# A change to a kernel

A Trainium2 kernel in raw Bass for eight cores. Each change is traced through the code before it is run; then its result is given, and at the end why.

## The inputs

From the reference program:

~~~python
D_MODEL = 2048
BATCH = 4
SEQ = 4096
DEPTH = 2
GRID_W = 64
CTX_LEN = 256
HEAD_DIM = 128
AXIS_DIM = HEAD_DIM // 2
ATT_Q_HEADS = 12
ATT_KV_HEADS = 4
ATT_GROUPS = ATT_Q_HEADS // ATT_KV_HEADS
ATT_WIDTH = ATT_Q_HEADS * HEAD_DIM
KV_WIDTH = ATT_KV_HEADS * HEAD_DIM
AUX_WIDTH = D_MODEL - ATT_WIDTH
AUX_GROUPS = 4
AUX_GROUP_DIM = AUX_WIDTH // AUX_GROUPS
CONV_WIDTH = 3
POOL_WINDOWS = (2, 4, 8, 16)
WINDOW = 128
Q_BLOCK = 128
BAND = Q_BLOCK + 2 * WINDOW
ROPE_THETA = 10000.0
FFN_HIDDEN = -(-8 * D_MODEL // (3 * 256)) * 256
N_MOD = 6
EPS = 1e-6
NEG_INF = -1e30
ATT_SCALE = HEAD_DIM ** -0.5
IN_WIDTHS_AB = (ATT_WIDTH, KV_WIDTH, KV_WIDTH, AUX_WIDTH, AUX_WIDTH, AUX_WIDTH)
IN_WIDTHS_CD = (ATT_WIDTH, KV_WIDTH, KV_WIDTH, AUX_WIDTH)
kernel_name = "hybrid_prefix_dit_block"
def setup_inputs(seed: int = 0) -> dict:
    key = jax.random.key(seed)
    keys = iter(jax.random.split(key, 64))
    f32 = jnp.float32
    def nrm(shape, scale):
        return jax.random.normal(next(keys), shape, f32) * scale
    def gain(n):
        return jnp.ones((n,), f32) + nrm((n,), 0.02)
    d_in_ab = sum(IN_WIDTHS_AB)
    d_in_cd = sum(IN_WIDTHS_CD)
    inp = {}
    inp['x'] = nrm((BATCH, SEQ, D_MODEL), 1.0)
    inp['c'] = nrm((BATCH, D_MODEL), 1.0)
    inp['ctx'] = nrm((BATCH, CTX_LEN, D_MODEL), 1.0)
    inp['c_ctx'] = nrm((D_MODEL,), 1.0)
    inp['l0_norm1_g'] = gain(D_MODEL)
    inp['l0_w_mod'] = nrm((D_MODEL, N_MOD * D_MODEL), 0.5 * D_MODEL ** -0.5)
    inp['l0_b_mod'] = nrm((N_MOD * D_MODEL,), 0.02)
    inp['l0_w_in'] = nrm((D_MODEL, d_in_ab), D_MODEL ** -0.5)
    inp['l0_q_norm_g'] = gain(HEAD_DIM)
    inp['l0_k_norm_g'] = gain(HEAD_DIM)
    inp['l0_conv_w'] = nrm((CONV_WIDTH, AUX_WIDTH), CONV_WIDTH ** -0.5)
    inp['l0_w_out'] = nrm((D_MODEL, D_MODEL), D_MODEL ** -0.5)
    inp['l0_norm2_g'] = gain(D_MODEL)
    inp['l0_w_gate'] = nrm((D_MODEL, FFN_HIDDEN), D_MODEL ** -0.5)
    inp['l0_w_up'] = nrm((D_MODEL, FFN_HIDDEN), D_MODEL ** -0.5)
    inp['l0_w_down'] = nrm((FFN_HIDDEN, D_MODEL), FFN_HIDDEN ** -0.5)
    inp['l1_norm1_g'] = gain(D_MODEL)
    inp['l1_w_mod'] = nrm((D_MODEL, N_MOD * D_MODEL), 0.5 * D_MODEL ** -0.5)
    inp['l1_b_mod'] = nrm((N_MOD * D_MODEL,), 0.02)
    inp['l1_w_in'] = nrm((D_MODEL, d_in_cd), D_MODEL ** -0.5)
    inp['l1_q_norm_g'] = gain(HEAD_DIM)
    inp['l1_k_norm_g'] = gain(HEAD_DIM)
    inp['l1_sink'] = nrm((ATT_Q_HEADS,), 0.5)
    inp['l1_pool_w'] = nrm((AUX_GROUPS, AUX_GROUP_DIM, AUX_GROUP_DIM), AUX_GROUP_DIM ** -0.5)
    inp['l1_pool_scale'] = gain(AUX_WIDTH)
    inp['l1_w_out'] = nrm((D_MODEL, D_MODEL), D_MODEL ** -0.5)
    inp['l1_norm2_g'] = gain(D_MODEL)
    inp['l1_w_gate'] = nrm((D_MODEL, FFN_HIDDEN), D_MODEL ** -0.5)
    inp['l1_w_up'] = nrm((D_MODEL, FFN_HIDDEN), D_MODEL ** -0.5)
    inp['l1_w_down'] = nrm((FFN_HIDDEN, D_MODEL), FFN_HIDDEN ** -0.5)
    inp['final_norm_g'] = gain(D_MODEL)
    return inp
~~~

## The kernel

This version passes the check below. Parts that the changes do not touch are left out, as marked.

~~~python
# ... lines 1 to 3 stand in the diff
import concourse.mybir as mybir
from concourse.bass_utils import run_bass_kernel_spmd
F32 = mybir.dt.float32
BF16 = mybir.dt.bfloat16
AF = mybir.ActivationFunctionType
ALU = mybir.AluOpType
D = 2048
KD = 16
S = 4096
LC = 256
HD = 128
NQH = 12
NKV = 4
FF = 5632
EPS = 1e-6
ATT_SCALE = HD ** -0.5
NOWN = 2176
NT = NOWN + LC
NALL = S + LC
NKT = NALL // 128
XBLK = [(0, 512), (512, 512), (1024, 512), (1536, 512), (2048, 384),
        (2432, 512), (2944, 512), (3456, 512), (3968, 384)]
XPAD = [512, 512, 512, 512, 388, 512, 512, 512, 384]
QBLK = XBLK[:5]
# ... lines 28 to 37 left out
V_CONV = _o + 16
# ... lines 39 to 41 left out
V_SEL = _o + 76
# ... lines 43 to 49 left out
class Slot:
    __slots__ = ("name", "w", "rs", "const", "lo", "hi", "over", "wt", "ws")
    def __init__(self, name):
# ... lines 53 to 56 left out
        self.lo = self.hi = None
        self.over = []
        self.wt = -1
        self.ws = None
class Sched:
    def __init__(self, nc):
        self.nc = nc
        self.q = {e: [] for e in ("pe", "act", "dve", "pool", "sp")}
# ... lines 65 to 72 left out
    def _wait(self, eng, tok):
# ... lines 74 to 79 left out
        if self.waited[eng].get(k, 0) >= val:
# ... lines 81 to 83 left out
    def _deps(self, eng, reads, writes):
        for s in reads:
            for o in s.over:
                assert o.wt <= s.wt, ("stale read", s.name, o.name)
            self._wait(eng, s.w)
            if s.ws:
                for tok in s.ws.values():
                    self._wait(eng, tok)
        for s in writes:
            if s.ws is not None:
# ... lines 94 to 98 left out
    def _mark(self, tok, reads, writes):
# ... lines 100 to 104 left out
        for s in writes:
            if s.ws is not None:
                s.ws[id(sem)] = tok
# ... lines 108 to 111 left out
    def late(self, q, out, in_, key, reads, writes, n=24):
        if not self.plan:
            self.held.append((self.nop + n, (q, out, in_, key, reads, writes)))
# ... lines 115 to 131 left out
    def op(self, eng, fn, reads=(), writes=()):
        if self.plan:
            return
        self.nop += 1
        self._flush(reads, writes)
        self._deps(eng, reads, writes)
        self.ecnt[eng] += 1
        tok = (self.esem[eng], self.ecnt[eng])
        self.q[eng].append(("op", fn, self.esem[eng]))
        self._mark(tok, reads, writes)
    def dma(self, q, out, in_, key, reads=(), writes=()):
# ... lines 143 to 146 left out
    def _dma(self, q, out, in_, key, reads=(), writes=()):
        if key not in self.dsem:
            self.dsem[key] = [self.nc.alloc_semaphore("ds_" + key), 0]
# ... lines 150 to 156 left out
    def finish(self):
        while self.held:
            self._dma(*self.held.popleft()[1])
        for o in self.esem:
            if self.ecnt[o] > 0:
                self._wait("sp", (self.esem[o], self.ecnt[o]))
        for ent in self.dsem.values():
            if ent[1]:
                self._wait("sp", (ent[0], ent[1]))
# ... lines 166 to 192 left out
class Side:
# ... lines 194 to 196 left out
    def add(self, gen):
        self.q.append(gen)
# ... lines 199 to 206 left out
    def drain(self):
        while self.step():
            pass
    def weave(self, main, rate, start=0.0):
        self.credit = -start
        for w in main:
            self.credit += rate * (1.0 if w is None else w)
# ... lines 214 to 219 left out
def build_program():
    nc = bass.Bass("TRN2", target_bir_lowering=False)
    sc = Sched(nc)
# ... lines 223 to 237 left out
    waux = din("w_aux", [4, 6, 128, 1024])
# ... lines 239 to 244 left out
    aux_d = dscr("aux", [4, 128, NT], BF16)
    u_d = dscr("ud", [128, 17, 512], BF16)
    hT_d = dscr("hT", [KD, 128, NT], F32)
    hn_d = dscr("hn", [KD, 128, NT], BF16)
    xn_d = dscr("xn1", [KD, 128, NT], BF16)
# ... lines 250 to 253 left out
    class Region:
        def __init__(self, at):
            self.at = at
        def take(self, name, words, parts=1):
            at = self.at
            self.at += words * parts
            assert self.at <= ARENA, (name, self.at)
            ss = []
            for i in range(parts):
                s = Slot(f"{name}{i}")
                s.lo, s.hi = at + i * words, at + (i + 1) * words
                for o in slots:
                    if o.lo < s.hi and s.lo < o.hi:
                        s.over.append(o)
                        o.over.append(s)
                ss.append(s)
            slots.extend(ss)
            return arena[:, at:at + words * parts], ss
    def bf(ap):
        return ap.bitcast(BF16)
    def v3(ap, a):
        return ap.rearrange("p (a b) -> p a b", a=a)
    R = Region(0)
    cb, (s_cb,) = R.take("cb", NCB // 2)
    cb = bf(cb)
    vecs, (s_vecs,) = R.take("vecs", NV)
    dvc, (s_dvc,) = R.take("dvc", 36)
    dvm, s_dvm = R.take("dvm", 32, 12)
    scvp, (s_scvp,) = R.take("scvp", 256)
    scvp = v3(bf(scvp), 16)
    mst, (s_mst,) = R.take("mst", 512)
    one32, (s_one32,) = R.take("one32", 128)
    NRING = 3
    ringa, s_ring = R.take("ring", 4096, NRING)
    ring = [bf(ringa[:, 4096 * i:4096 * (i + 1)]) for i in range(NRING)]
    s_quad = [[[[Slot(f"quad{i}{w}{a}{b}") for b in range(2)] for a in range(2)] for w in range(2)]
              for i in range(NRING)]
    BASE = R.at
    R = Region(BASE)
    xnA, s_xnA = [], []
    for b in range(5):
        a, (s_,) = R.take(f"xnA{b}", 16 * XPAD[b] // 2)
        xnA.append(v3(bf(a), 16))
        s_xnA.append(s_)
    p1 = R.at
    XG, s_XG = R.take("XG", 1024, 9)
    XG = [XG[:, 1024 * i:1024 * (i + 1)] for i in range(9)]
    p2 = R.at
    R2 = Region(p1)
    csA, s_csA = R2.take("csA", NT, 2)
    p3 = R2.at
    zb, (s_zall,) = R2.take("zb", 2440)
    gcS, s_gcS = R2.take("gcS", 512, 2)
# ... lines 307 to 312 stand in the diff
            a, s = R.take(pre + nm, w, k)
            o[nm] = [a[:, w * i:w * (i + 1)] for i in range(k)]
            if h:
                o[nm] = [bf(x) for x in o[nm]]
            o["s_" + nm] = s
        return o
    RA = Region(p2)
    TA = tset(RA, (("ko", 2, 256, 1), ("vb", 2, 256, 1), ("rs", 1, 512, 0), ("ta", 2, 512, 0), ("sqn", 5, 256, 1),
                   ("cs1", 4, 512, 0), ("tr", 1, 512, 0), ("tk", 2, 512, 0), ("t5", 1, 512, 0), ("sqh", 2, 256, 1),
                   ("kn", 2, 256, 1)))
    TX = tset(Region(p2 + 1024), (("tr", 1, 512, 0), ("tk", 1, 512, 0), ("ko", 2, 256, 1), ("kn", 1, 256, 1)), "x")
    TQ = {k: TA[k] + TX.get(k, []) for k in TA}
    TK = dict(TA, tk=TA["tk"] + [mst], s_tk=TA["s_tk"] + [s_mst])
    SQ = [list(TA["sqn"]), list(TA["s_sqn"])]
    at_ta = p2 + 256 * 4 + 512
    for i in range(4):
        a, s = Region(at_ta + 256 * i).take(f"sqx{i}", 256)
        SQ[0].append(bf(a))
        SQ[1] += s
    assert s[0].hi == at_ta + 1024 and TA["s_ta"][0].lo == at_ta and TA["s_ta"][1].hi == at_ta + 1024
    def place(off, name, words, parts=1, half=False):
        a, s = Region(BASE + off).take(name, words, parts)
        o = [a[:, words * i:words * (i + 1)] for i in range(parts)]
        return ([bf(x) for x in o] if half else o), s
    assert p1 - BASE == 19488 and p3 - BASE == 24352 and p2 - BASE == 28704
# ... lines 338 to 341 left out
    for i, off in ((0, 29216), (1, 4352)):
        a, s_qa[i] = Region(BASE + off).take(f"qa{i}_", 256, 16)
        qa[i] = v3(bf(a), 16)
    hnst, s_hnst = place(8448, "hnst", 1024, 2, True)
    hnst = [v3(x, 4) for x in hnst]
    a, s_Xb = Region(BASE + 10496).take("Xb", 512, 16)
    Xb = v3(a, 16)
    TBs = tset(Region(BASE + 24352), (("tA", 2, 512, 0), ("rs", 1, 512, 0), ("ta", 2, 512, 0), ("sq", 2, 512, 0),
# ... lines 350 to 355 left out
    a, s_Pw = Region(BASE + 33312).take("Pw", 256, 10)
    Pw = [bf(a[:, 1280 * i:1280 * (i + 1)]) for i in range(2)]
# ... lines 358 to 371 left out
    class FSet:
        def __init__(self, pre, T, hn, X, aT, S, tmp, hb, sqf):
            self.T, H = T, T // 2
            self.H = H
            def many(nm, w, offs, half=False):
                o, ss = [], []
                for i, off in enumerate(offs):
                    (x,), (y,) = place(off, f"{pre}{nm}{i}_", w, 1, half)
# ... lines 380 to 444 left out
    banks = [pairs[i // 2][:, (i % 2) * 512:(i % 2 + 1) * 512] for i in range(8)]
    s_bank = [Slot(f"bank{i}") for i in range(8)]
    s_dram = {}
    def sd(name):
        if name not in s_dram:
            s_dram[name] = Slot("d_" + name)
            s_dram[name].ws = {}
        return s_dram[name]
    class WStream:
# ... lines 454 to 473 left out
        def take(self, src, reads=()):
            if sc.plan:
                self.items.append((src, reads))
                return 0
            u = self.used
            self.used += 1
            self.pump()
            assert u < self.loaded, "ring too short for what is held"
            return self.slot.pop(u)
        def release(self, i):
            if sc.plan:
                return
            self.free.append(i)
            self.pump()
    ws = WStream()
    def w16(u, n=512):
        return ring[u][:, 0:16 * n].rearrange("p (k n) -> p k n", k=16)
    ones = cb[:, C_ONES:C_ONES + 128]
    rotm = cb[:, C_ROT:C_ROT + 128]
    def vcol(c, n=1):
        return vecs[:, c:c + n]
# ... lines 495 to 502 left out
    def mm(e, out, lhsT, rhs, start, stop):
        return e.matmul(out, lhsT=lhsT, rhs=rhs, start=start, stop=stop)
    def mod_gen(l, p, bk=7):
        for t in range(4):
            u = ws.take(W[l]["mod"][4 * p + t])
            wt = w16(u)
            wb = banks[bk]
            def f1(e, wt=wt, wb=wb):
                for kk in range(4):
                    for g in range(4):
                        k = 4 * kk + g
                        ins = mm(e, wb[32 * g:32 * g + 32, :], scvp[:, k, :], wt[:, k, :], kk == 0, kk == 3)
# ... lines 515 to 520 left out
            def f2(e, wb=wb):
                for cc in range(4):
                    ins = mm(e, wb[:, 2 * cc:2 * cc + 2], mst[:, 128 * cc:128 * cc + 128], vcol(V_SEL, 2), True, True)
# ... lines 524 to 569 left out
        for (lo, hi, j) in segs:
# ... lines 571 to 573 left out
    def apply2(l, pb_, c, segs, ta, s_ta, dst, s_dst, eng="act"):
        for (lo, hi, j) in segs:
# ... lines 576 to 619 left out
    def head_item(u, cc, T, src, s_src, c0, n, gcol, cs, s_cs, store, first=False, last=False, wsrc=None, post=None):
# ... lines 621 to 627 left out
        ko, s_ko = ix(T, "ko", h)
        t5, s_t5 = ix(T, "t5", h)
        def proj():
            pbk.append(next_bank())
            pb = pbk[0]
            if first:
                u[0] = ws.take(wsrc)
            wt = w16(u[0])
            def f(e):
                for k in range(KD):
                    ins = mm(e, banks[pb][:, 0:n], wt[:, k, cc * 128:cc * 128 + 128], src[:, k, c0:c0 + n],
                             k == 0, k == KD - 1)
                return ins
# ... lines 641 to 643 left out
        def s1():
            pb = pbk[0]
# ... lines 646 to 656 left out
        def s2b():
            pb = pbk[0]
# ... lines 659 to 679 left out
    def tok_item(u, T, src, s_src, c0, store, first=False, last=False, wsrc=None, post=None):
        v = vcount[0]
        vcount[0] += 1
        bk = []
        vb, s_vb = ix(T, "vb", v)
        def proj():
# ... lines 686 to 688 left out
            wt = w16(u[0])
            def f(e):
                for k in range(KD):
                    ins = mm(e, banks[bk[0]][:, :], src[:, k, c0:c0 + 128], wt[:, k, :], k == 0, k == KD - 1)
                return ins
# ... lines 694 to 721 left out
    def norm0_gen(i):
# ... lines 723 to 733 left out
        if i == 0:
            for c in range(KD):
                src, ss = xc(c)
                apply1(0, 1, c, segs0(b), src, ss, TA["rs"][0], TA["s_rs"][0], src, ss)
            for t in range(4):
                yield
                for c in range(4 * t, 4 * t + 4):
                    apply2(0, 0, c, segs0(b), *xc(c), xnA[tgt][:, c, :], s_xnA[tgt])
# ... lines 742 to 745 left out
        for c in range(KD + 1):
            if c < KD:
                src, ss = xc(c)
                apply1(0, 1, c, segs0(b), src, ss, TA["rs"][0], TA["s_rs"][0], *ix(TA, "ta", c))
            if c > 0:
                apply2(0, 0, c - 1, segs0(b), *ix(TA, "ta", c - 1), xnA[tgt][:, c - 1, :], s_xnA[tgt])
# ... lines 752 to 756 left out
    def load_csA():
        for t in range(2):
            sc.dma("sp", csA[:, NT * t:NT * (t + 1)], rope[t, :, 0:NT], key=f"csA{t}", writes=[s_csA[t]])
    def stage_a0(side):
# ... lines 761 to 776 left out
        for i, b in enumerate(order0):
            a, n = XBLK[b]
            tgt = i if b > 4 else b
            def pre(i=i):
                side.drain()
# ... lines 782 to 788 left out
            for h in range(NKV):
                it = head_item(uk, h, TK, xnA[tgt], [s_xnA[tgt]], 0, n, DC_QG + 1,
                               (cs[0][:, 0:n], cs[1][:, 0:n]), s_cs,
                               (kT_d[0][h, :, a:a + n], sd(f"kT0_{h}_{b}")),
# ... lines 793 to 798 left out
            for t in range(nt):
                vi.append(tok_item(uv, TA, xnA[tgt], [s_xnA[tgt]], t * 128, vstore(0, a // 128 + t),
# ... lines 801 to 803 left out
        side.drain()
        items = []
        for t in range(3):
            u = [0]
            for hh in range(4):
                for b in range(5):
                    a, n = QBLK[b]
                    h = 4 * t + hh
                    items.append(head_item(u, hh, TQ, xnA[b], [s_xnA[b]], 0, n, DC_QG,
                                           (csA[:, a:a + n], csA[:, NT + a:NT + a + n]), s_csA,
                                           (q_d[0][h, :, a:a + n], sd(f"q0_{b}")),
                                           first=(hh == 0 and b == 0), last=(hh == 3 and b == 4),
                                           wsrc=W[0]["win"][t]))
        nq = len(items)
        conv_items(items)
        for t in range(4):
            def keep(t=t):
                u = ws.take(W[1]["wout"][t])
                sc.dma("sp", wo_d[t], ring[u], key="wo1", reads=[s_ring[u]], writes=[sd(f"wo{t}")])
                ws.release(u)
            items[(12, 32, 52, nq + 7)[t]]["pre"] = keep
        items[nq + 6]["pre"] = lambda: stage_b0(side, 0)
# ... lines 826 to 838 stand in the diff
                    u[0] = ws.take(waux[c])
                    if c == 0:
                        sc.op("dve", lambda e: e.memset(zb[:, :], 0.0), writes=[s_zall])
                wt = w16(u[0], 384)
                o = (1, 2, 0)[which - 1] * 128 if which else 0
                def g(e):
                    for k in range(KD):
                        ins = mm(e, banks[bk[0]][:, 0:n], wt[:, k, o:o + 128], xnA[b][:, k, 0:n], k == 0, k == KD - 1)
                    return ins
                sc.op("pe", g, reads=[s_ring[u[0]], s_xnA[b]], writes=[s_bank[bk[0]]])
                if last:
# ... lines 850 to 856 stand in the diff
                gi = b % 2
                def A1():
                    sc.op("act", lambda e: e.activation(out=gcS[gi][:, 0:n], in_=banks[bk[0]][:, 0:n], func=AF.Copy),
                          reads=[s_bank[bk[0]]], writes=[s_gcS[gi]])
                items.append(dict(proj=f, s1=A1))
                f2, bk2, n2 = aproj(c, 2, b, False, False)
                def A2():
                    for (lo, hi, zc) in zcols(b):
                        sc.op("dve", lambda e, lo=lo, hi=hi, zc=zc: e.tensor_tensor(
                            out=zb[:, zc:zc + hi - lo], in0=banks[bk2[0]][:, lo:hi], in1=gcS[gi][:, lo:hi], op=ALU.mult),
# ... lines 867 to 899 stand in the diff
        i = 0
        while i < len(flat):
            g = [flat[i]]
            if gs == 2 and i + 1 < len(flat) and units[flat[i + 1][0]]["N"] == units[flat[i][0]]["N"]:
                g.append(flat[i + 1])
            groups.append(g)
            i += len(g)
        NG = len(groups)
        LA = len(S) // gs - 1
        LP = 1 if gs == 2 else 2
        first_g, last_g = {}, {}
        for gi, g in enumerate(groups):
            for ui, ti in g:
                first_g.setdefault(ui, gi)
                last_g[ui] = gi
# ... lines 915 to 922 left out
        cnt = [0, 0, 0]
        def nxt(k, bufs, sl):
            b = cnt[k] % len(bufs)
            cnt[k] += 1
# ... lines 927 to 968 left out
        def qk(gi):
            for k, (ui, ti) in enumerate(groups[gi]):
                un = units[ui]
                n = un["N"]
                out = banks[sb(gi, k)][:, 0:n]
                if un.get("a"):
                    out = out.rearrange("p (a b) -> p a b", a=un["a"])
                sc.op("pe", lambda e, un=un, ti=ti, out=out: mm(e, out, un["tiles"][ti][0], un["q"], True, True),
                      reads=un["kvs"] + un["qs"], writes=[s_bank[sb(gi, k)]])
# ... lines 978 to 994 left out
        def pv(gi):
            for k, (ui, ti) in enumerate(groups[gi]):
                un = units[ui]
                n = un["N"]
                ob = O[ui % 2]
                sc.op("pe", lambda e, un=un, ti=ti, k=k, n=n, ob=ob: mm(
                    e, banks[ob][:, 0:n], un["tiles"][ti][1], P(gi, k, n), ti == 0, ti == len(un["tiles"]) - 1),
                    reads=un["kvs"] + [s_P[gi % 4]], writes=[s_bank[ob]])
# ... lines 1003 to 1011 left out
        def fin(ui):
            un = units[ui]
# ... lines 1014 to 1037 left out
        for ui, un in enumerate(units):
# ... lines 1039 to 1064 left out
    def band_gen(units, S, O, DB):
        NU, LA = len(units), len(S) - 1
        def qk(si):
            un = units[si // 5]
            bk = S[si % len(S)]
            def f(e):
                for (k, lo, hi) in un["qk"][si % 5]:
                    ins = mm(e, banks[bk][:, lo:hi], k, un["q"][:, lo:hi], True, True)
                return ins
# ... lines 1074 to 1102 left out
        def pv(h, j):
            un = units[h]
# ... lines 1105 to 1107 left out
            def f(e):
                for (v, lo, hi) in un["pv"][k]:
                    ins = e.matmul(banks[ob][:, lo:hi], lhsT=v, rhs=p[:, lo:hi], start=j == 0, stop=j == 4,
                                   skip_group_check=True)
                return ins
# ... lines 1113 to 1121 left out
        def out(h):
            un = units[h]
# ... lines 1124 to 1128 left out
        for h, un in enumerate(units):
# ... lines 1130 to 1158 left out
    def load_qa(l, p, part=None):
        b = ORD[l][p]
        a, n = QBLK[b]
        i = (p + l) % 2
        qrd = [sd(f"q0_{b}")] if l == 0 else [sd(f"q1x_{t}_{si}") for t in range(2) for si, (x, y) in enumerate(SPL0[t])
                                              if a < TB[t][0] + y and TB[t][0] + x < a + n]
        for t in range(3 if part != 1 else 0):
            sc.dma("sp", qa[i][:, 4 * t:4 * t + 4, 0:n], q_d[l][4 * t:4 * t + 4, :, a:a + n].rearrange("h p n -> p h n"),
                   key=f"qa{i}{t}", reads=qrd, writes=s_qa[i][4 * t:4 * t + 4])
        if l == 0 and part != 0:
            sc.dma("sp", qa[i][:, 12:16, 0:n], aux_d[:, :, a:a + n].rearrange("h p n -> p h n"),
                   key=f"qa{i}3", reads=[sd(f"aux_{b}")], writes=s_qa[i][12:16])
# ... lines 1171 to 1173 left out
    def load_Xb(l, p, only=None):
        b = ORD[l][p]
        a, n = QBLK[b]
        for g in range(4) if only is None else (only,):
            if l == 0:
                src = xB[b][g].rearrange("p (c n) -> p c n", c=4)[:, :, 0:n]
                rd = []
            else:
                src = hT_d[4 * g:4 * g + 4, :, a:a + n].rearrange("c p n -> p c n")
                rd = hslots(a, n, "L0")
            sc.dma("sp", Xb[:, 4 * g:4 * g + 4, 0:n], src, key=f"Xb{g}", reads=rd, writes=s_Xb[4 * g:4 * g + 4])
# ... lines 1185 to 1191 left out
    def norm2_gen(l, p, nblk, cost=0.7, eng="act"):
        b = ORD[l][p]
        for c in range(KD + 1):
            if c < KD:
                apply1(l, 4, c, oseg(b), Xb[:, c, :], s_Xb[c], TBs["rs"][0], TBs["s_rs"][0], *ix(TBs, "ta", c))
            if c > 0:
                d = c - 1
                h = (d // 4) % 2
                apply2(l, 3, d, oseg(b), *ix(TBs, "ta", d), hnst[h][:, d % 4, :], s_hnst[h], eng)
                if d % 4 == 3:
                    hn_store(l, b, d)
            if p + 1 < nblk and c > 0 and c % 4 == 0:
                load_Xb(l, p + 1, c // 4 - 1)
            yield cost
    def wout_gen(l, p, nblk, F, prev, ahead=0, last=False, mid=None):
        b = ORD[l][p]
        a, n = QBLK[b]
# ... lines 1209 to 1214 left out
        def square(d):
# ... lines 1216 to 1219 left out
            else:
                sc.op("dve", lambda e: e.tensor_tensor(out=sq[:, 0:n], in0=Xb[:, d, 0:n], in1=Xb[:, d, 0:n],
                                                       op=ALU.mult), reads=[s_Xb[d]], writes=[s_sq])
        def add(d):
            if d > 0:
                sq, s_sq = ix(TBs, "sq", d)
                sc.op("dve", lambda e: e.tensor_tensor(out=acc[:, 0:n], in0=acc[:, 0:n], in1=sq[:, 0:n], op=ALU.add),
                      reads=[s_acc, s_sq], writes=[s_acc])
        for t in range(4):
            u = ws.take(W[0]["wout"][t]) if l == 0 else ws.take(wo_d[t], [sd(f"wo{t}")])
            wt = w16(u)
            for c in range(4):
                dch = 4 * t + c
                bk = F[dch % len(F)]
                if last and t == 0 and c == 0:
                    for c_ in range(4):
                        def f0(e, wt=wt, c=c_, bk=F[c_]):
                            for k in list(range(8)) + list(range(12, 16)):
                                ins = mm(e, banks[bk][:, 0:n], wt[:, k, c * 128:c * 128 + 128], qa[i][:, k, 0:n],
                                         k == 0, False)
                            return ins
                        sc.op("pe", f0, reads=[s_ring[u]] + s_qa[i][0:8] + s_qa[i][12:16], writes=[s_bank[F[c_]]])
# ... lines 1242 to 1245 left out
                for kq in range(4) if not (last and t == 0) else ():
                    def f(e, wt=wt, c=c, kq=kq, bk=bk):
                        for k in range(4 * kq, 4 * kq + 4):
                            ins = mm(e, banks[bk][:, 0:n], wt[:, k, c * 128:c * 128 + 128], qa[i][:, k, 0:n],
                                     k == 0, k == KD - 1)
                        return ins
                    sc.op("pe", f, reads=[s_ring[u]] + s_qa[i][4 * kq:4 * kq + 4], writes=[s_bank[bk]])
                    if kq == 0:
# ... lines 1254 to 1256 left out
                    if kq == 3 and dch > 0:
                        square(dch - 1)
                    if kq == 2 and dch > 1:
                        add(dch - 2)
                    if kq < 3:
                        yield 1.0
                if last and t == 0:
                    def f1(e, wt=wt, c=c, bk=bk):
                        for k in range(8, 12):
                            ins = mm(e, banks[bk][:, 0:n], wt[:, k, c * 128:c * 128 + 128], qa[i][:, k, 0:n],
                                     False, k == 11)
                        return ins
                    sc.op("pe", f1, reads=[s_ring[u]] + s_qa[i][8:12], writes=[s_bank[bk]])
# ... lines 1270 to 1273 left out
                if c == 3:
                    ws.release(u)
                for (lo, hi, j) in oseg(b):
                    sc.op("dve", lambda e, dch=dch, lo=lo, hi=hi, j=j, bk=bk: e.scalar_tensor_tensor(
                        out=Xb[:, dch, lo:hi], in0=banks[bk][:, lo:hi], scalar=mcol(l, j, 2, dch),
                        in1=Xb[:, dch, lo:hi], op0=ALU.mult, op1=ALU.add),
                        reads=[s_bank[bk], s_mod(l, 2), s_Xb[dch]], writes=[s_Xb[dch]])
                if c == 3:
                    sc.late("sp", hT_d[4 * t:4 * t + 4, :, a:a + n].rearrange("c p n -> p c n"),
                            Xb[:, 4 * t:4 * t + 4, 0:n], f"hs{t}", s_Xb[4 * t:4 * t + 4], [sd(f"hm{l}_{b}")], 60)
                yield 1.0 if len(F) > 1 else 1.3
        if p + 2 < nblk:
            load_qa(l, p + 2)
        square(KD - 1)
        yield 1.0 if l == 0 else 3.0
        add(KD - 2)
        add(KD - 1)
        yield 1.0 if l == 0 else 3.0
        bk = F[0]
        sc.op("pe", lambda e: mm(e, banks[bk][:, 0:n], one32[:, :], acc[:, 0:n], True, True),
              reads=[s_acc, s_one32], writes=[s_bank[bk]])
        rstd(n, bk, TBs["rs"][0][:, 0:n], TBs["s_rs"][0])
        yield 1.5
    def wout_last(side, l, p, nblk, prev):
# ... lines 1298 to 1304 stand in the diff
        side.add(norm2_gen(l, p, nblk, 2.0))
    def stage_b0(side, step=1):
        kvl = [(p, g) for p in range(5) for g in range(NKV)]
        def kv_load(k):
            if k >= len(kvl):
                return
            b, g = kvl[k]
            i = k % 2
            sc.dma("sp", kvb[i][:, 0:NALL], kT_d[0][g], key=f"kv{i}k",
                   reads=[sd(f"kT0_{g}_{x}") for x in range(9)], writes=[s_kvb[i]])
            sc.dma("sp", kvb[i][:, NALL:2 * NALL], v_d[0][g].rearrange("p t d -> p (t d)"), key=f"kv{i}v",
                   reads=[sd(f"v0_{t}") for t in range(NKT)] + [s_kvb[i]], writes=[s_kvb[i]])
        if step == 0:
            kv_load(0)
# ... lines 1319 to 1326 stand in the diff
            q, s_q = qa[p % 2], s_qa[p % 2]
            new = []
            for g in range(NKV):
                k = NKV * p + g
                kv = kvb[k % 2]
# ... lines 1332 to 1341 stand in the diff
                                        out=q[:, h, 0:n], outs=[s_q[h]], hook=hook if h == 3 * g else None))
                else:
                    sl = s_q[3 * g:3 * g + 3]
                    new.append(dict(q=q[:, 3 * g:3 * g + 3, 0:128], qs=sl, N=384, a=3, tiles=tiles, kvs=kvs,
                                    out=q[:, 3 * g:3 * g + 3, 0:128], outs=sl, hook=hook))
                    for h in range(3 * g, 3 * g + 3):
# ... lines 1348 to 1366 stand in the diff
                sc.dma("sp", dst[:, :, 0:256], kT_d[1][:, :, NOWN:NT].rearrange("g p n -> p g n"), key="kc1",
                       reads=[sd("kT1_1")], writes=[s_])
            else:
                sc.dma("sp", dst[:, :, :].rearrange("p g (t d) -> p g t d", t=2),
                       v_d[1][:, :, 17:19, :].rearrange("g p t d -> p g t d"), key="vc1",
                       reads=[sd("v1_17"), sd("v1_18")], writes=[s_])
        load_ub(0)
        kw_load(0)
        load_qa(1, 0)
    def win(b):
        j0 = 4 * b
        return j0, max(j0 - 1, 0), min(j0 + 4, 16)
    def load_ub(b):
        if b < 4:
            j0, lo, hi = win(b)
            sc.dma("sp", ub[:, 0:hi - lo + 1, :], u_d[:, lo:hi + 1, :], key="ub",
                   reads=[sd(f"u_{t}") for t in range(lo, hi + 1)], writes=[s_ub])
    def kw_load(b):
        if b < 4:
# ... lines 1386 to 1388 left out
            sc.dma("sp", kw[i][:, :, 0:128 * nb], kT_d[1][:, :, 128 * lo:128 * (hi + 1)].rearrange("g p n -> p g n"),
                   key=f"kw{i}", reads=[sd("kT1_0")] + ([sd("kT1_1")] if b > 1 else []), writes=[s_kw[i]])
            sc.dma("sp", vw[i][:, :, 0:128 * nb].rearrange("p g (t d) -> p g t d", d=128),
                   v_d[1][:, :, lo:hi + 1, :].rearrange("g p t d -> p g t d"), key=f"vw{i}",
                   reads=[sd(f"v1_{t}") for t in range(lo, hi + 1)], writes=[s_vw[i]])
    def stage_b1(side):
        def pool_gen(b, F=(6, 7)):
            j0, lo, hi = win(b)
            i = (b + 1) % 2
            for g in range(4):
                b0, b1 = F[g % 2], F[(g + 1) % 2]
                def f(e, g=g, b0=b0):
                    for qt in range(4):
                        jt = j0 + qt
                        rels = [r for r in (-1, 0, 1) if lo <= jt + r <= hi]
                        for ii, r in enumerate(rels):
                            wh = 3 if (jt == 0 and r == 0) else (r + 1)
                            bm = cb[:, C_BM + (g * 4 + wh) * 128:C_BM + (g * 4 + wh + 1) * 128]
                            ins = mm(e, banks[b0][:, qt * 128:(qt + 1) * 128],
                                     ub[:, jt + r - lo, g * 128:(g + 1) * 128], bm, ii == 0, ii == len(rels) - 1)
                    return ins
                sc.op("pe", f, reads=[s_ub, s_cb], writes=[s_bank[b0]])
                pi = g % 2
                sc.op("act", lambda e, pi=pi, b0=b0: e.activation(out=pls[pi][:, :], in_=banks[b0][:, :], func=AF.Copy),
                      reads=[s_bank[b0]], writes=[s_pls[pi]])
                yield
                sc.op("pe", lambda e, g=g, pi=pi, b1=b1: mm(e, banks[b1][:, :], cb[:, C_PW + g * 128:C_PW + (g + 1) * 128],
                                                     pls[pi][:, :], True, True),
                      reads=[s_pls[pi], s_cb], writes=[s_bank[b1]])
                sc.op("dve", lambda e, g=g, b1=b1: e.tensor_scalar(out=qa[i][:, 12 + g, :], in0=banks[b1][:, :],
                                                            scalar1=vcol(V_PSC + g), scalar2=None, op0=ALU.mult),
                      reads=[s_bank[b1], s_vecs], writes=[s_qa[i][12 + g]])
                yield 1.5
            load_ub(b + 1)
        load_Xb(1, 0)
        load_qa(1, 1)
        steps = [iter(())]
# ... lines 1426 to 1432 left out
        for b in range(4):
# ... lines 1434 to 1436 left out
            for h in range(NQH):
# ... lines 1438 to 1449 left out
                def begin(b=b):
                    side.drain()
                    if b > 1:
                        steps[0] = norm2_gen(1, b - 2, 4)
                    side.add(beside(pool_gen(b), steps[0], 7))
                def start(b=b):
                    kw_load(b + 1)
                    if b > 0:
                        side.add(wout_gen(1, b - 1, 4, (6, 7), steps[0]))
                units.append(dict(q=q[:, h, :], s_q=s_qa[1 - i][h], lo=0 if j0 else 128, qk=parts(kt, kc1),
                                  pv=parts(vt, vc1), kvs=[s_kc1, s_vc1, s_kw[i], s_vw[i]], sink=dcol(DC_SINKE + h),
                                  rate=(0.2, 1.4, 1.55, 1.55)[b], hooks=[(-3, begin), (6, start)] if h == 0 else []))
        side.weave(band_gen(units, (0, 1, 2), (3, 4), 5), 1.0)
        side.drain()
        wout_last(side, 1, 3, 4, norm2_gen(1, 2, 4))
# ... lines 1465 to 1496 left out
    def ffn_gen(l, tb, loads, after=None):
# ... lines 1498 to 1500 left out
        H, N = fs.H, fs.N
        hn, s_hn, X, s_X, S, s_S, tmp, s_tmp = fs.hn, fs.s_hn, fs.X, fs.s_X, fs.S, fs.s_S, fs.tmp, fs.s_tmp
# ... lines 1503 to 1535 left out
        def unit(u, wh, ui, f0, sums):
# ... lines 1537 to 1556 left out
            pb = [banks[i][:, 0:N] for i in (a, b, c)]
# ... lines 1558 to 1560 left out
            def prod(A, sA, B, sB, out, s_out, start):
                def f(e):
                    for k in range(8):
                        ins = e.matmul(out, lhsT=A[:, k, :], rhs=B[k], start=start and k == 0, stop=k == 7,
                                       skip_group_check=True)
                    return ins
                sc.op("pe", f, reads=[sA] + sB, writes=[s_out])
# ... lines 1568 to 1623 left out
                        def f():
                            if len(us_) < jj + 2:
                                us_.append(ws.take(W[l]["wgu"][half * 11 + jj + 1]))
                            ssum(us_[jj + 1], 0, m)
# ... lines 1628 to 1658 left out
        for half in range(2):
# ... lines 1660 to 1671 left out
            def add():
                if pend:
                    o, so, a, b = pend.pop(0)
                    sc.op("dve", lambda e: e.tensor_tensor(out=accf[:, a:b], in0=accf[:, a:b], in1=o, op=ALU.add),
                          reads=[s_accf, so], writes=[s_accf])
            for t in range(8):
                u = ws.take(W[l]["wd"][half * 8 + t])
                wt = ring[u][:, 0:5632].rearrange("p (f n) -> p f n", f=22)
                for c2 in range(2):
# ... lines 1681 to 1683 left out
                    for si, (a, b) in enumerate(spl):
                        bk = q[0] % 4
                        q[0] += 1
                        def f(e, a=a, b=b, bk=bk, c2=c2, wt=wt):
                            for f_ in range(22):
                                ins = mm(e, banks[bk][:, 0:b - a], wt[:, f_, c2 * 128:c2 * 128 + 128], aT[f_][:, a:b],
                                         f_ == 0, f_ == 21)
                            return ins
# ... lines 1692 to 1739 left out
        for si, (a, b) in enumerate(spl):
# ... lines 1741 to 1747 left out
            for t in range(8):
                u = ws.take(W[l]["wd"][8 + t])
                wt = ring[u][:, 0:5632].rearrange("p (f n) -> p f n", f=22)
                for c2 in range(2):
# ... lines 1752 to 1756 left out
                    def f(e, a=a, b=b, bk=bk, c2=c2, wt=wt):
                        for f_ in range(22):
                            ins = mm(e, banks[bk][:, 0:b - a], wt[:, f_, c2 * 128:c2 * 128 + 128], aT[f_][:, a:b],
                                     f_ == 0, f_ == 21)
                        return ins
# ... lines 1762 to 1797 left out
    def norm1_gen(tb):
# ... lines 1799 to 1802 left out
        for g in range(KD // w):
            for si, (a, b) in enumerate(SPL0[tb]):
                n = b - a
                segs = [(0, n, 0)]
                if tb == 1 and b > NOWN - c0:
                    m = max(NOWN - c0 - a, 0)
                    segs = ([(0, m, 0)] if m else []) + [(m, n, 1)]
# ... lines 1810 to 1812 left out
        cnt = [0]
        def compute(p, X, s_X):
            g, a, b, segs = p[3:]
# ... lines 1816 to 1849 left out
    def load_xn1(g):
        T = TB[0][1]
        sc.dma("sp", xn1[0][g], xn_d[2 * g:2 * g + 2, :, 0:T].rearrange("c p n -> p c n"),
               key=f"xn1{g}", reads=[sd(f"xn1_{g}")], writes=[s_xn1[0][g]])
    def a1_items(side, tb):
# ... lines 1855 to 1876 left out
        for which in range(2):
# ... lines 1878 to 1897 left out
        items[0]["pre"] = pre if tb == 0 else (lambda: (side.drain(), pre()))
# ... lines 1899 to 1901 left out
    def body():
        hcount[0] = vcount[0] = bcount[0] = 0
        side = Side()
# ... lines 1905 to 1910 left out
        side.drain()
# ... lines 1912 to 1915 left out
        side.drain()
# ... lines 1917 to 1920 left out
        side.drain()
        side.add(paced(final_gen(), 6.0))
        side.weave(ffn_gen(1, 1, {}), 1.0)
        side.drain()
    sc.plan = True
    body()
    sc.plan = False
# ... lines 1928 to 1998 left out
def _tiles(w, kp, n):
    w = np.asarray(w, np.float32)
    K, N = w.shape
# ... lines 2002 to 2021 left out
def kernel(**inp):
# ... lines 2023 to 2032 left out
    for core in range(8):
# ... lines 2034 to 2061 left out
        cw = np.asarray(inp["l0_conv_w"], f32)
        if mirror:
            cw = cw[::-1]
# ... lines 2065 to 2069 left out
        cv = np.zeros((128, 16, 2), f32)
# ... lines 2071 to 2084 left out
    for core in range(8):
# ... lines 2086 to 2092 left out
~~~

## The check

Each version is built for the chip and then run in the instruction-level simulator with its race detector on. The run must end, and the outputs must be finite and agree with the reference within bounds. A version can fail by a data race, a semaphore race, a deadlock, NaN or inf, wrong values, a read of memory that it has not written, or a refusal by the build. The simulator fills memory that was never written with NaN and refuses most reads of bytes that still belong to an earlier tile. The race detector takes semaphore waits and drains, with what follows from them, as order. Queue order serves between TensorE's matmuls and transposes, except in the row-tile case below; on another engine it does not order a compute instruction's write after an earlier compute instruction's read, whatever the distance. It also counts as data races, when nothing orders them, two engines on one PSUM bank and 32-partition quadrant, reads included; two matmuls from different row tiles of one tiling mode into one bank and quadrant; and two Pool instructions in which different Q7 cores both read or both write the same 16 partitions, the cores being counted from each operand's start partition. A wait on an engine's compute instruction covers its earlier compute instructions. Most reads of SBUF or PSUM bytes last written under another tensor's name are refused, padding included.

## Change 1, to the kernel above

~~~diff
--- before.py
+++ after.py
@@ -1,3 +1,4 @@
+import itertools
 import numpy as np
 from collections import deque
 import concourse.bass as bass
@@ -307,6 +308,12 @@
     gcS = [gcS[:, 512 * i:512 * i + 512] for i in range(2)]
     cvt, (s_cvt,) = R2.take("cvt", 512)
     assert R2.at <= p2
+    sv, (s_sv,) = Region(BASE + 28336).take("sv", 20)
+    (zb2, (s_zb2,)), (cvt2, (s_cvt2,)) = (Region(BASE + o).take(nm, w) for o, nm, w in
+                                          ((25376, "zb2", 1420), (27820, "cvt2", 512)))
+    gcB, s_gcB = Region(BASE + 26796).take("gcB", 512, 2)
+    koB, s_koB = Region(BASE + 28448).take("koB", 256, 2)
+    koB = [bf(koB[:, 256 * i:256 * (i + 1)]) for i in range(2)]
     def tset(R, spec, pre=""):
         o = {}
         for nm, k, w, h in spec:
@@ -826,13 +833,12 @@
         for _ in pipe(items):
             pass
     def conv_items(items):
-        zseg = {4: [(0, 128, 2049), (128, 384, 2179), (384, 385, 2177)]}
         cnt = [0, 0]
         u = [0]
         def aproj(c, which, b, first, last):
             bk = []
             cnt[0] += 1
-            n = QBLK[b][1] + (1 if b == 4 and which else 0)
+            n = 512
             def f():
                 bk.append(next_bank())
                 if first:
@@ -850,7 +856,7 @@
                     ws.release(u[0])
             return f, bk, n
         def zcols(b):
-            return zseg.get(b, [(0, 512, 1 + 512 * b)])
+            return [(0, 512, 1 + 512 * b)]
         for c in range(4):
             def gcu(b, c=c):
                 f, bk, n = aproj(c, 1, b, b == 0, False)
@@ -867,33 +873,95 @@
                             reads=[s_bank[bk2[0]], s_gcS[gi]], writes=[s_zall])
                 items.append(dict(proj=f2, s1=A2))
             def gb(b, c=c):
-                f, bk, n = aproj(c, 0, b, False, b == 4)
+                f, bk, n = aproj(c, 0, b, False, b == 1)
                 p = cnt[1]
                 cnt[1] += 1
                 a = QBLK[b][0]
                 def A():
-                    cw = V_CONV + 3 * c
-                    for (lo, hi, zc) in zcols(b)[:2]:
-                        m = hi - lo
-                        o = cvt[:, lo:hi]
-                        sc.op("dve", lambda e, o=o, zc=zc, m=m: e.tensor_scalar(
-                            out=o, in0=zb[:, zc:zc + m], scalar1=vcol(cw + 1), scalar2=None, op0=ALU.mult),
-                            reads=[s_zall, s_vecs], writes=[s_cvt])
-                        for d, w in ((-1, 0), (1, 2)):
-                            sc.op("dve", lambda e, o=o, zc=zc, m=m, d=d, w=w: e.scalar_tensor_tensor(
-                                out=o, in0=zb[:, zc + d:zc + d + m], scalar=vcol(cw + w), in1=o,
-                                op0=ALU.mult, op1=ALU.add), reads=[s_zall, s_vecs, s_cvt], writes=[s_cvt])
+                    m = 512 - 2 * b
+                    taps(zb, s_zall, 1 + 512 * b, m, c, cvt, s_cvt)
                     ko, sko = ix(TA, "ko", p)
-                    sc.op("dve", lambda e: e.tensor_tensor(out=ko[:, 0:n], in0=banks[bk[0]][:, 0:n], in1=cvt[:, 0:n],
+                    sc.op("dve", lambda e: e.tensor_tensor(out=ko[:, 0:m], in0=banks[bk[0]][:, 0:m], in1=cvt[:, 0:m],
                                                            op=ALU.mult),
                           reads=[s_bank[bk[0]], s_cvt], writes=[sko])
-                    sc.late("sp", aux_d[c, :, a:a + n], ko[:, 0:n], f"{sko.name}", [sko], [sd(f"aux_{b}")])
+                    if b == 1:
+                        sc.op("act", lambda e: e.activation(out=sv[:, 5 * c:5 * c + 2], in_=banks[bk[0]][:, 510:512],
+                                                            func=AF.Copy), reads=[s_bank[bk[0]]], writes=[s_sv])
+                        sc.op("act", lambda e: e.activation(out=sv[:, 5 * c + 2:5 * c + 5], in_=zb[:, 1022:1025],
+                                                            func=AF.Copy), reads=[s_zall], writes=[s_sv])
+                    sc.late("sp", aux_d[c, :, a:a + m], ko[:, 0:m], f"{sko.name}", [sko], [sd(f"aux_{b}")])
                 items.append(dict(proj=f, s1=A))
             gcu(0)
-            for b in range(1, 5):
-                gcu(b)
-                gb(b - 1)
-            gb(4)
+            gcu(1)
+            gb(0)
+            gb(1)
+    def taps(z, s_z, zc, m, c, cv, s_cv, lo=0):
+        cw = V_CONV + 3 * c
+        o = cv[:, lo:lo + m]
+        sc.op("dve", lambda e: e.tensor_scalar(out=o, in0=z[:, zc:zc + m], scalar1=vcol(cw + 1), scalar2=None,
+                                               op0=ALU.mult), reads=[s_z, s_vecs], writes=[s_cv])
+        for d, w in ((-1, 0), (1, 2)):
+            sc.op("dve", lambda e, d=d, w=w: e.scalar_tensor_tensor(
+                out=o, in0=z[:, zc + d:zc + d + m], scalar=vcol(cw + w), in1=o, op0=ALU.mult, op1=ALU.add),
+                reads=[s_z, s_vecs, s_cv], writes=[s_cv])
+    def conv_gen(bk):
+        segs = {2: [(0, 512, 3)], 3: [(0, 512, 515)], 4: [(0, 128, 1027), (128, 384, 1157), (384, 385, 1155)]}
+        cnt = [0]
+        sc.op("dve", lambda e: e.memset(zb2[:, :], 0.0), writes=[s_zb2])
+        pb = banks[bk]
+        for c in range(4):
+            u = ws.take(waux[c])
+            wt = w16(u, 384)
+            def prod(which, b, n):
+                for kq in range(4):
+                    def f(e, kq=kq):
+                        for k in range(4 * kq, 4 * kq + 4):
+                            ins = mm(e, pb[:, 0:n], wt[:, k, 128 * which:128 * which + 128], xnA[b][:, k, 0:n],
+                                     k == 0, k == KD - 1)
+                        return ins
+                    sc.op("pe", f, reads=[s_ring[u], s_xnA[b]], writes=[s_bank[bk]])
+                    if kq < 3:
+                        yield 1.0
+            def conv(b):
+                n, a = QBLK[b][1], QBLK[b][0]
+                for lo, hi, zc in segs[b][:2]:
+                    taps(zb2, s_zb2, zc, hi - lo, c, cvt2, s_cvt2, lo)
+                ko, sko = koB[cnt[0] % 2], s_koB[cnt[0] % 2]
+                cnt[0] += 1
+                sc.op("dve", lambda e: e.tensor_tensor(out=ko[:, 0:n], in0=pb[:, 0:n], in1=cvt2[:, 0:n], op=ALU.mult),
+                      reads=[s_bank[bk], s_cvt2], writes=[sko])
+                sc.late("sp", aux_d[c, :, a:a + n], ko[:, 0:n], f"{sko.name}", [sko], [sd(f"aux_{b}")])
+            sc.op("act", lambda e, c=c: e.activation(out=zb2[:, 0:3], in_=sv[:, 5 * c + 2:5 * c + 5], func=AF.Copy),
+                  reads=[s_sv], writes=[s_zb2])
+            for b in (2, 3, 4):
+                n = QBLK[b][1] + (b == 4)
+                yield from prod(1, b, n)
+                g, s_g = gcB[:, 512 * (b % 2):512 * (b % 2) + n], s_gcB[b % 2]
+                sc.op("act", lambda e, g=g, n=n: e.activation(out=g, in_=pb[:, 0:n], func=AF.Copy),
+                      reads=[s_bank[bk]], writes=[s_g])
+                yield 1.3
+                yield from prod(2, b, n)
+                for lo, hi, zc in segs[b]:
+                    sc.op("dve", lambda e, lo=lo, hi=hi, zc=zc, g=g: e.tensor_tensor(
+                        out=zb2[:, zc:zc + hi - lo], in0=pb[:, lo:hi], in1=g[:, lo:hi], op=ALU.mult),
+                        reads=[s_bank[bk], s_g], writes=[s_zb2])
+                yield 1.3
+                if b == 2:
+                    taps(zb2, s_zb2, 1, 2, c, cvt2, s_cvt2)
+                    ko, sko = koB[cnt[0] % 2], s_koB[cnt[0] % 2]
+                    cnt[0] += 1
+                    sc.op("dve", lambda e, ko=ko, c=c: e.tensor_tensor(
+                        out=ko[:, 0:2], in0=sv[:, 5 * c:5 * c + 2], in1=cvt2[:, 0:2], op=ALU.mult),
+                        reads=[s_sv, s_cvt2], writes=[sko])
+                    sc.late("sp", aux_d[c, :, 1022:1024], ko[:, 0:2], f"{sko.name}", [sko], [sd("aux_1")])
+                else:
+                    yield from prod(0, b - 1, 512)
+                    conv(b - 1)
+                    yield 1.3
+            yield from prod(0, 4, 384)
+            ws.release(u)
+            conv(4)
+            yield 1.3
     def attn_gen(units, gs, S, O, DB):
         flat = [(ui, ti) for ui, un in enumerate(units) for ti in range(len(un["tiles"]))]
         groups = []
@@ -1298,7 +1366,7 @@
         xs = xsum_gen(l, 0)
         for k, _ in enumerate(wout_gen(l, p, nblk, (0, 1, 2, 3), prev, 0, True,
                                        lambda: load_hn(l, 0, (0, 4, 1, 5, 2, 6, 3, 7)))):
-            if k >= 28:
+            if k >= 24:
                 next(xs, None)
         for _ in xs:
             pass
@@ -1319,8 +1387,8 @@
             load_qa(0, 0, 0)
             return
         load_qa(0, 0, 1)
-        load_qa(0, 1)
-        steps = [iter(())]
+        load_qa(0, 1, 0)
+        steps, tail = [iter(())], [None]
         units = []
         for p, b in enumerate(ORD[0]):
             n = QBLK[b][1]
@@ -1332,10 +1400,7 @@
                 tiles = [(kv[:, 128 * t:128 * t + 128], kv[:, NALL + 128 * t:NALL + 128 * t + 128], None)
                          for t in range(NKT)]
                 kvs = [s_kvb[k % 2]]
-                def hook(k=k):
-                    kv_load(k + 1)
-                    if k == 1:
-                        load_Xb(0, 0)
+                hook = lambda k=k: kv_load(k + 1)
                 if b < 4:
                     for h in range(3 * g, 3 * g + 3):
                         new.append(dict(q=q[:, h, 0:n], qs=[s_q[h]], N=n, tiles=tiles, kvs=kvs,
@@ -1348,19 +1413,23 @@
                         new.append(dict(q=q[:, h, 128:384], qs=[s_q[h]], N=256, tiles=tiles[17:19],
                                         kvs=kvs, out=q[:, h, 128:384], outs=[s_q[h]]))
             for un in new:
-                un["rate"] = (0.105, 0.345, 0.4, 0.97, 0.4)[p]
+                un["rate"] = (0.78, 0.345, 0.4, 0.97, 0.4)[p]
             def start(p=p):
                 steps[0] = norm2_gen(0, p - 2, 5, 0.7, "dve") if p > 1 else iter(())
                 side.add(wout_gen(0, p - 1, 5, (7,), steps[0], 5))
+                if p == 4:
+                    tail[0] = norm2_gen(0, 3, 5, 0.7, "dve")
+                    side.add(itertools.islice(tail[0], 9))
             if p > 0:
-                new[0]["before"] = side.drain
+                new[0]["before"] = side.drain if p > 1 else lambda: (side.drain(), load_Xb(0, 0), load_qa(0, 1, 1))
                 new[0]["start"] = start
             units += new
+        side.add(conv_gen(7))
         for p in (2, 3, 4):
             side.add(mod_gen(0, p))
         side.weave(attn_gen(units, 2, (0, 1, 2, 3), (4, 5), 6), 1.0, 1.0)
         side.drain()
-        wout_last(side, 0, 4, 5, norm2_gen(0, 3, 5))
+        wout_last(side, 0, 4, 5, tail[0])
     def b1_loads():
         for t, (dst, s_) in enumerate(((kc1, s_kc1), (vc1, s_vc1))):
             if t == 0:
~~~

### Trace

1. The diff in order.
 - `import itertools`.
 - New regions: `sv` at BASE+28336 (20 words), `zb2` at 25376 (1420), `cvt2` at 27820 (512), `gcB` at 26796 (2 x 512), `koB` at 28448 (2 x 256).
 - `conv_items`: only blocks 0 and 1 remain. `zcols` has one segment, `gb(1)` is last and saves five columns per c into `sv`.
 - New `taps` helper.
 - New `conv_gen(bk)`: blocks 2, 3, 4 as side work on bank 7, with weights `waux[c]` taken again.
 - `wout_last`: `k >= 28` becomes 24.
 - `stage_b0`: `load_qa(0, 1, 0)` first; part 1 and `load_Xb(0, 0)` come after the drain at p=1. `hook` is a lambda, rate p=0 is 0.78, the norm tail is split by `islice(tail[0], 9)`, and `side.add(conv_gen(7))` precedes the `mod_gen` calls.

2. Regions in words. `zb` is 24352..26792, `gcS` 26792..27816, `cvt` 27816..28328. `sv` is 28336..28356, clear of them. `zb2` is 25376..26796, `gcB` 26796..27820, `cvt2` 27820..28332, all below `sv`. `koB` is 28448..28960, ending below `qa0` at 29216. `koB[1]` overlaps `TA` ko0 at 28704..28960, and `take` records that in `over`. `TBs` starts at 24352 with `tA` to 25376, so `zb2` starts just after `tA`. Which later `TBs` members attention uses during p=0 is in omitted lines. The printed addresses show no clash.

3. Are blocks 2 to 4 of `xnA` still alive during p=0? `xnA2` is 8192..12288, `xnA3` 12288..16384, `xnA4` 16384..19488. `qa1` starts at 4352. Its part 0 ends at 4352+12*256 = 7424, inside `xnA1`. Part 1 is 7424..8448 and reaches `xnA2`; `Xb` is 10496..18688. Both are moved to `lambda: (side.drain(), load_Xb(0, 0), load_qa(0, 1, 1))`, after `conv_gen`. The address of `kvb` is omitted. The passing code loads `kvb[0]` at item nq+6 while conv items still read every `xnA`, so `kvb[0]` lies outside them. The place of `kvb[1]` is not shown.

4. Column arithmetic. The first part holds z for tokens 0..1023 at `zb` columns 1..1024. `gb(1)` outputs m = 510 tokens, 512..1021. Saved are bank columns 510:512 (the first projection of tokens 1022 and 1023) and `zb[1022:1025]` (z of 1021, 1022, 1023). In `conv_gen`, `zb2[0:3]` takes those three values and block 2 begins at column 3 with token 1024. `taps(zb2, s_zb2, 1, 2, ...)` uses columns 0..3 and gives tokens 1022 and 1023. Block 3 at 515 and block 4 at 1027 follow. 1155 is token 2048+128 of the z row, before the context at 1157; the extra column 384 goes to 1155 and the context segment ends at 1413. The old constants 2049, 2179 and 2177 minus 1022 give 1027, 1157 and 1155. The maximum read is 1413, inside 1420. This closes.

5. Bank 7 in p=0. Attention has S = 0..3, O = 4, 5 and DB = 6. `conv_gen` and `mod_gen` share 7 but run in sequence on one side queue. Each `prod` starts at `k == 0` and stops at k=15, and no other group enters the bank between its yields. `s_bank[bk]` orders the ACT and DVE reads against the next start. `activation` and `tensor_tensor` read PSUM and write SBUF, which is legal on those engines. This closes.

6. Dram order. `aux_1` gets columns 512..1021 from `gb(1)` and 1022:1024 from `conv_gen`, both marked `sd("aux_1")`. Its load into `qa1` comes after the drain. The first `aux` load depends on the omitted `ORD`. Rate 0.97 at p=3 fits the short block there. Nothing printed contradicts block 0 first.

7. When does a queued function run? `op` does `self.q[eng].append(("op", fn, self.esem[eng]))`; it does not call `fn`. The whole body is recorded first, and the engine code is made from the lists later. So any free variable in `fn` has its final value, while `reads` and `writes` are evaluated at once. The older loops bind this way: `def f1(e, wt=wt, wb=wb)`, `def f(e, wt=wt, c=c, kq=kq, bk=bk)`. `aproj` sets `wt` inside `f`, a fresh frame per call.

8. Apply that to `conv_gen`. `taps` receives `c` as an argument and `cw`, `o` are locals of the call: fine. In `conv`, `n` and `ko` are locals of the call: fine. The `sv` copy has `c=c`, the z product has `lo, hi, zc, g`, and the two-column product has `ko=ko, c=c`: fine. In `prod`, `which`, `b` and `n` are parameters, one frame per generator, and `kq=kq` is bound: fine.

9. What of `wt` in `prod`? `def f(e, kq=kq)` reads `wt[:, k, 128 * which:...]`. `wt` is neither a parameter nor a local of `prod`; it belongs to `conv_gen`, assigned per c by `wt = w16(u, 384)`. Redefining `prod` for each c does not help, since all four share that one cell. After c=3 the cell holds c=3's ring view. So every queued convolution matmul for c = 0, 1, 2 addresses the slot of c=3, while its dependency was recorded on `s_ring[u]` of its own c.

10. Do the slots differ? `NRING = 3`, and `take`/`release` pump the stream ahead. No other consumer takes while `conv_gen` runs, as side generators run in order and attention takes no weights. Starting with all slots free, the trips give c=0 slot A, c=1 slot B, c=2 slot C, c=3 slot A again. The pump body is omitted, but `self.free.append(i)` then `self.pump()` gives this rotation. c=0 and c=3 agree by chance; c=1 and c=2 do not.

11. Follow c=1. `ws.release(u)` after c=0 frees A, and the pump loads `waux[3]` into A. That DMA waits only for recorded readers of A, up to c=0's last product. c=1's matmuls wait for the load of B, yet read A. Nothing makes them wait for the `waux[3]` load into A, nor that load for them. c=2 likewise waits on C and reads A. The first recorded wait on the A load is at c=3. TensorE reads and a DMA write of the same SBUF bytes are therefore unordered. The Trainium skill, DMA page, says only the full completion increment shows that the data has landed, and these matmuls do not wait for it.

12. Numbers: even without a detector, c=1 and c=2 would multiply by group 0's or group 3's weights, giving wrong `aux` values. The bytes in A are initialised, so NaN is not the first sign.

13. Remaining places. `hook = lambda k=k: kv_load(k + 1)` binds k. `tail[0]` advances 9 of its 17 steps and `wout_last` receives the rest. The earlier `k >= 24` start of `xsum_gen` meets omitted lines and cannot be judged. In `conv_items`, 6 items per c put `pre` at nq+6 and nq+7 inside 24 items, and at most two ring slots are held there.

14. Weighing: the late-bound `wt` follows directly from printed lines and reaches the ring before any output exists. It causes an unordered DMA write against TensorE reads, with wrong values behind it. The race detector should report the overlap first, so the forecast is a data race on the weight ring.

Verdict before the run: it fails with a data race (chance of passing: 5 in 100).

### Result

The version failed with a data race.

~~~text
PsumBankConflict: PSUM bank conflict (core 0): DVE READ(pair0) and the earlier Activation READ(pair0) both use PSUM bank 0, partitions 0-31, and nothing orders them: the earlier instruction is Activation instruction #697 and engine DVE is only synchronized with Activation instructions through #696.
Prior Instruction I-41291 : ACT Activation out=[dt.float32@arena_set+43878:[[53208, 128], [1, 2]]] in=[dt.float32@pair0_set+510:[[1024, 128], [1, 2]], 0, 1, 0] func=ActivationFunctionType.Copy  update:S[es_act]++1
Current Instruction I-51763 : DVE TensorTensor out=[dt.bfloat16@arena_set+89004:[[106416, 128], [1, 510]]] in=[dt.float32@pair0_set:[[1024, 128], [1, 510]], dt.float32@arena_set+43358:[[53208, 128], [1, 510]]] op=AluOpType.mult  update:S[es_dve]++1
~~~

## Trying a fix

The message is about a place the trace did not reach: `A` in `gb(1)` of `conv_items`. The current instruction is the DVE `ko` product, reading 510 columns of `pair0` from column 0. The earlier one is Activation #697, the new copy of columns 510:512 into `sv`. Both read PSUM bank 0, and bank rules ignore disjoint columns. Each waits for the projection, but the copy, recorded after the product with only `s_bank[bk[0]]` as its read, never waits for DVE. DVE first runs three taps, so ACT can read before or beside the product. The change's `sv` copy set this off. A repair can order the two reads; listing `sko`, which the product writes, makes the copy wait for it. Separately, step 9's late-bound `wt` stands in `prod` and is mended by binding it.

~~~diff
--- before.py
+++ after.py
@@ -887,5 +887,5 @@
                     if b == 1:
                         sc.op("act", lambda e: e.activation(out=sv[:, 5 * c:5 * c + 2], in_=banks[bk[0]][:, 510:512],
-                                                            func=AF.Copy), reads=[s_bank[bk[0]]], writes=[s_sv])
+                                                            func=AF.Copy), reads=[s_bank[bk[0]], sko], writes=[s_sv])
                         sc.op("act", lambda e: e.activation(out=sv[:, 5 * c + 2:5 * c + 5], in_=zb[:, 1022:1025],
                                                             func=AF.Copy), reads=[s_zall], writes=[s_sv])
@@ -915,5 +915,5 @@
             def prod(which, b, n):
                 for kq in range(4):
-                    def f(e, kq=kq):
+                    def f(e, kq=kq, wt=wt):
                         for k in range(4 * kq, 4 * kq + 4):
                             ins = mm(e, pb[:, 0:n], wt[:, k, 128 * which:128 * which + 128], xnA[b][:, k, 0:n],
~~~

The ACT copy now waits for the DVE product that writes `sko`, so the two reads of the bank cannot meet. The edge points back in recorded order, so no cycle arises, and no space is added. Binding `wt` makes each product read the ring slot whose load it waited for. The remaining risk is a second fault in the left-out lines, for instance around `xsum_gen` starting at 24 or the reused scratch; the printed regions and columns close, so a pass is likelier than not. Chance of passing: 80 in 100.

The patched version passed the check.

The pass confirms that the patched version meets the check; it was not run on a chip. Reading `sko` cures the fault with a real wait: the copy, and what follows it on ACT, now runs after the product. The `wt=wt` hunk was not tested alone. One correction: the cause says "a place the trace did not reach", but step 4 names `gb(1)` and its saved bank columns 510:512; it missed only their order against the product.

## Why change 1 failed

The check counts two engines on one bank and quadrant as a race when nothing orders them, reads included. `_deps` waits on a read slot's writer, so two readers stay unordered. Before the change only DVE read that bank after each `gb` projection.

A chip can be harmed: the Trainium skill's PSUM page measured ScalarE and VectorE reads colliding even at disjoint columns, mostly with wrong data. Whether these two would meet in time on a chip was not tested.

The trace in hindsight. Right outcome by a wrong cause: the reported pair is two PSUM readers, not the weight ring. Step 4 noted the copy of bank columns 510:512 but never compared it with the DVE product; step 5 tested only bank 7.

Step 14 is false: "The race detector should report the overlap first". The first report is a PSUM bank conflict between DVE and Activation.

The late-bound `wt` of steps 7 to 11 is a second fault, likely real: `op` queues `fn` uncalled. The patched version removes it with `wt=wt`. It was not run alone, so the result does not settle it. Steps 7 and 10 rest on omitted emission and pump code. Step 3 on `kvb[0]`, and step 6 on `ORD`, were inferred from omitted lines.

To carry over. When a change adds a second engine's read of a PSUM bank and quadrant, check that something orders it against the other engine's read, even at disjoint columns; a tracker that never orders a read against a read will not.
